# A change to a kernel

A Trainium2 kernel in raw Bass. Each change is traced through the code before it is run; then its result is given, and at the end why.

## The inputs

From the reference program:

~~~python
D_MODEL = 1024
BATCH = 1
SEQ = 256
DEPTH = 1
D_MIX = D_MODEL
D_CONF = D_MIX // 4
D_ATT = D_MIX // 4
D_SC = D_MIX // 4
D_POOL = D_MIX - D_CONF - D_ATT - D_SC
HEAD_DIM = 64
N_ATT_HEADS = D_ATT // HEAD_DIM
CONF_KERNEL = 31
SC_KERNEL = 3
POOL_WINDOWS = (2, 4, 8, 16)
N_POOL_GROUPS = len(POOL_WINDOWS)
POOL_GROUP_DIM = D_POOL // N_POOL_GROUPS
D_FF = 4 * D_MODEL
D_PLE = 256
Q_BLOCK = 128
EPS = 1e-6
SPLITS = (2 * D_CONF, D_ATT, D_ATT, D_ATT, N_ATT_HEADS, D_SC, D_SC, D_SC, D_POOL)
D_IN = sum(SPLITS)
SPLIT_IDX = tuple(int(s) for s in np.cumsum(SPLITS)[:-1])
DEPTH_2 = 2
N_EVEN = (DEPTH_2 + 1) // 2
N_ODD = DEPTH_2 // 2
ROPE_THETA = 10000.0
MLA_HEADS = 8
MLA_Q_LORA = 384
MLA_KV_LORA = 256
MLA_NOPE = 64
MLA_ROPE = 32
MLA_V = 64
DIFF_HEADS = 4
DIFF_HD = 64
DIFF_V = 2 * DIFF_HD
A_IN = MLA_Q_LORA + MLA_KV_LORA + MLA_ROPE + 2 * DIFF_HEADS * 2 * DIFF_HD + DIFF_HEADS * DIFF_V
A_MIX = MLA_HEADS * MLA_V + DIFF_HEADS * DIFF_V
SSM_HEADS = 8
def setup_inputs(seed=0):
    out = dict(first_inputs(seed))
    for name, value in second_inputs(seed + 1).items():
        if name != "x":
            out[name + "_2"] = value
    return out
def setup_inputs(seed=0):
    import zlib
    import numpy as np
    out = dict(_drawn_inputs(seed))
    spreads = {}
    factors = {'b_forget': 8.0,
     'conf_ln_g': 2.872,
     'conf_ln_b': 7.677,
     'pool_scale': 2.773,
     'g_ple_pre': 5.235,
     'a_q_norm_2': 8.0,
     'a_kv_norm_2': 8.0,
     'a_lq1_2': 5.757,
     'a_lk1_2': 200.0,
     'a_subln_2': 9.11,
     's_conv_b_2': 6.762,
     's_d_2': 200.0,
     's_norm_2': 39.65,
     'h_g_norm_2': 72.714,
     'h_lower_bound_2': 8.0,
     'norm_ffn_2': 5.936,
     'a_lq2_2': 5.433,
     'a_lk2_2': 4.901,
     's_dt_bias_2': 8.0,
     's_a_log_2': 8.0}
    for name, (base, spread) in spreads.items():
        noise = np.random.default_rng([zlib.crc32(name.encode()), seed]).standard_normal(out[name].shape)
        drawn = base * np.exp(spread * noise) if base else spread * noise
        out[name] = jnp.asarray(drawn.astype(out[name].dtype))
    for name, factor in factors.items():
        out[name] = (out[name] * factor).astype(out[name].dtype)
    return out
~~~

## The kernel

This version passes the check below. Parts that the changes do not touch are left out, as marked.

~~~python
from contextlib import ExitStack
import numpy as np
import concourse.bass as bass
from concourse import mybir
ALU = mybir.AluOpType
ACT = mybir.ActivationFunctionType
F32 = mybir.dt.float32
F32R = mybir.dt.float32r
BF16 = mybir.dt.bfloat16
I32 = mybir.dt.int32
AX = mybir.AxisListType.X
EPS = 1e-6
LAMBDA0 = 0.8 - 0.6 * float(np.exp(-0.3 * 0))
# ... lines 14 to 18 left out
TAPS = 31
C_ID, C_MA, C_MT, C_ONE, C_ROPE = 0, 128, 256, 384, 512
C_N = C_ROPE + 2 * 96
P_COLS = [("g_mix_pre", 8), ("dw", 2 * TAPS), ("ln_g", 2), ("ln_b", 2), ("sc", 6), ("pool_scale", 2), ("cw", 32), ("cb", 8),
          ("qn", 3), ("kvn", 2), ("subln", 1), ("s_norm", 4), ("g_norm", 1), ("lb0", 4), ("lb1", 4),
          ("bf", 1), ("dtb", 1), ("alog", 1), ("fq", 2), ("fk", 8), ("eps", 1), ("mhalf", 4), ("sel", 8)]
# ... lines 25 to 30 left out
STEPS = {
    "act_first": ("act_hs act_first_high act_forget_high act_forget_probs act_pool_out act_short_tap act_masks act_sigmoid act_q act_k act_v act_pool_v act_short_h act_pool_diff act_forget_exp "
                  "act_forget_turned act_forget_out act_conf_std act_conf_silu act_conf_out"),
    "act_attention": ("act_latent act_dq act_dk act_dv act_lambda act_q_latent act_k_latent act_v_latent act_qk_turned "
                      "act_exp act_map_turned act_latent_out act_back"),
# ... lines 36 to 41 left out
    "dve_attention": ("dve_rope_read dve_rope dve_latent dve_lambda dve_row_max dve_map_inverse dve_map_weight "
# ... lines 43 to 57 left out
    def up(self, name, *step):
        s, by = STEPS_OF.get(name, name), 16 if name.startswith("dma") else 1
        n = self.now.get(s, 0) + by
        self.now[s] = n
        assert self.value.setdefault((name, step), n) == n, (name, step)
        return self.semaphore(s), by
    def at(self, name, *step):
        return self.semaphore(STEPS_OF.get(name, name)), self.value[name, step] if self.filled else 1
# ... lines 66 to 76 left out
def program(nc, D, out):
    with ExitStack() as ctx:
# ... lines 79 to 86 left out
        up, at = tally.up, tally.at
# ... lines 88 to 115 left out
        st = sb("st", [128, 96])
# ... lines 117 to 119 left out
        def P(name, i=0, n=1):
            return prm[:, P_AT[name] + i:P_AT[name] + i + n]
# ... lines 122 to 153 left out
        sc.at = 9088
# ... lines 155 to 225 left out
        S = {}
# ... lines 227 to 248 left out
        S["aout"] = {i: krows(D["a_w_out_2"], 2 * i, 2) for i in (2, 3, 0, 1)}
# ... lines 250 to 260 left out
            return at("dve_lo", i)
        def raw_of(i):
            return raw[i % NRAW][:, 0:slots[i][1] * slots[i][2]]
        def high_of(i):
            return wh[:, i % NW, 0:slots[i][1] * slots[i][2]]
        def low_of(i):
            return wl[:, i % NW, 0:slots[i][1] * slots[i][2]]
        def turned_pair(i):
            return i % NW == NW - 1
        def place(i, j):
            k = (j - i) ^ turned_pair(i)
            return slice(256 * k, 256 * k + 256)
        GAIN_ROW = [None, D["g_mlp_pre"], D["g_ple_pre"], *(D[f"norm_{k}_{l}"] for l in range(2) for k in ("mix", "ffn"))]
        ROW = {1: rows[:, 0, :], 2: rows[:, 1, :], 3: rows[:, 0, :]}
        ROW_READY = {1: ("dma_row0", 0), 2: ("dma_row1", 0), 3: ("dma_row0", 1)}
        ACC = {1: ((6, 0), (7, 2)), 2: ((6, 0), (3, 1)), 3: ((7, 2), (3, 1)), 4: ((4, 2), (7, 3)), 5: ((7, 1), (0, 2)),
               6: ((5, 2), (7, 1)), 7: ((7, 6), (0, 2))}
        TURN = {0: ((0, 1), (2, 3)), 1: ((4, 5), (6, 0)), 2: ((7, 2), (4, 5)), 3: ((6, 0), (6, 0)), 4: ((1, 0), (4, 2)),
                5: ((6, 5), (6, 5)), 6: ((6, 0), (5, 2))}
        LAST = {1: S["out"][0], 2: DOWN["ff"][15], 3: S["gate"][3], 4: S["aout"][1], 5: DOWN["f0"][10], 6: S["sout"][3],
                7: DOWN["f1"][10]}
        def sums_ready(n, tb, half):
            return at("pe_slot", LAST[n]) if (tb, half) == (1, 1) else at("pe_sums", n, tb, half)
        HEADS = {"ff": 4, "f0": 2, "f1": 2}
        HEAD = {"ff": ((3, 1), (4, 5)), "f0": ((6, 5), (1, 0)), "f1": ((3, 4), (6, 0))}
        RING = {"ff": ((4, 5), (7, 2)), "f0": ((3, 4), (6, 5)), "f1": ((1, 5), (3, 4))}
        NORM = {"ff": 1, "f0": 4, "f1": 6}
# ... lines 288 to 294 stand in the diff
                    do[steps(i)[t - i]](i)
        LOGIT_BANK = (6, 2, 0, 4, 1, 2, 3, 5, 3, 7, 6, 3, 7, 5, 0, 1)
        TURN_BANK = {1: 0, 3: 2, 5: 4, 7: 2, 8: 4, 9: 1, 10: 3, 11: 4, 12: 6, 13: 0, 14: 5, 15: 0}
        MIX_BANK = {1: 1, 3: 2, 5: 5, 7: 6, 8: 0, 9: 1, 10: 2, 11: 5, 12: 6, 13: 1, 14: 6, 15: 5}
        BACK_BANK = {1: (1, 0), 3: (1, 0), 5: (4, 2), 7: (7, 3)}
        LEVEL_BANK = {0: (7, 7), 1: (2, 5), 2: (6, 0), 3: (2, 5), 4: (6, 0), 5: (3, 4), 6: (6, 0), 7: (3, 4), 8: (6, 0)}
        SEG_BANK = (3, 4, 3, 4, 3, 4, 3, 4)
        XBC_BANK = (2, 5, 6, 0)
        def tensor(e):
            def mm(o, a, b, start, stop):
                return e.matmul(o, a, b, start=start, stop=stop, skip_group_check=True)
            def mm3(o, a, al, b, bl, start, stop):
                mm(o, a, b, start, False)
                mm(o, al, b, False, False)
                return mm(o, a, bl, False, stop)
            def turn(o, x):
                return e.transpose(o, x, C(C_ID))
            def weight(i):
                return [y.rearrange("p (k n) -> p k n", k=slots[i][1]) for y in (high_of(i), low_of(i))]
            def feat(i, o):
                wH, wL = weight(i)
                kt, nt = slots[i][1], slots[i][2] // 128
                e.wait_ge(*at("act_high", i))
                for t in range(nt):
                    c, y = slice(128 * t, 128 * t + 128), o[:, 256 * t:256 * t + 256]
                    for x in (xh, xl):
                        for k in range(kt):
# ... lines 322 to 401 left out
            def norm_turn(n, tb):
                for c in range(2):
                    e.wait_ge(*(at("act_hs", n, c) if (n, tb) == (0, 1) else at("dve_hs", n, tb, c)))
                    for k in range(4):
                        d = turn(ps[TURN[n][tb][c]][:, 128 * k:128 * k + 128],
# ... lines 407 to 445 left out
            def logits(o, q_, k_):
# ... lines 447 to 451 left out
            def turn_map(o, p):
                for j in range(3):
                    d = turn(o[:, 128 * j:128 * j + 128], p[:, 128 * j:128 * j + 128])
                return d
            def first_mixer():
# ... lines 457 to 468 left out
                for n, (w, x) in enumerate(((wH, xh), (wH, xl), (wL, xh))):
                    for t in range(2):
                        if n == 0:
                            e.wait_ge(*(at("act_high", 0) if t else at("act_first_high")))
                        elif n == 2:
                            e.wait_ge(*(halves_ready(S["a"]) if t else at("dve_first_low")))
                        elif t == 0:
# ... lines 476 to 481 left out
                for n, (w, x) in enumerate(((wfr[0], xh), (wfr[0], xl), (wfr[1], xh))):
                    if n == 0:
                        e.wait_ge(*at("act_forget_high"))
                    elif n == 2:
# ... lines 486 to 507 left out
                def forget_logits(i):
                    e.wait_ge(*at("dve_forget_keys", i))
                    logits(ps[(6, 7, 1, 5)[i]], qm[:, i, :], kx[:, i, :]).then_inc(*up("pe_forget_logits", i))
# ... lines 511 to 594 left out
            def ffn(l):
# ... lines 596 to 604 left out
                def head_turn(tb, t0, m, b):
                    for k in range(m):
# ... lines 607 to 610 left out
                        d = turn(ps[b][:, 128 * k:128 * k + 128], SC[:, f:f + 128])
# ... lines 612 to 660 left out
                for j in range(head, n):
# ... lines 662 to 670 left out
                    else:
                        if j == head + 1:
                            e.wait_ge(*at("dve_head_low", l, 1, 6))
                        elif j > head:
# ... lines 675 to 684 left out
                    if j >= 3:
                        if j - 3 >= head:
                            e.wait_ge(*at("dve_hidden_low", l, j - 3))
                        elif gated:
# ... lines 689 to 737 left out
            def attention():
# ... lines 739 to 741 left out
                for i in range(4):
# ... lines 743 to 745 left out
                    if i == 1:
                        e.wait_ge(*at("dve_rope", "d", 1, 1))
                        for j in range(2):
                            for tb in range(2):
                                o = ps[((3, 7), (1, 2))[j][tb]]
                                for k in range(4):
                                    d = turn(o[:, 128 * k:128 * k + 128], roped[:, j, tb, 128 * k:128 * k + 128])
                                d.then_inc(*up("pe_roped", j, tb))
                def map_logits(i):
# ... lines 755 to 763 left out
                    elif i in (1, 9, 10):
                        pass
                    elif i in (4, 7):
                        e.wait_ge(*at("act_dv" if i == 4 else "act_v_latent", 1))
                    elif i == 13:
                        e.wait_ge(*at("dve_diff_out", 5, 1))
                    elif i in (14, 15):
                        e.wait_ge(*at("act_latent_out", i - 6))
                    elif i in (2, 3):
                        e.wait_ge(*at("dve_latent_x", 1, 1))
                    elif i == 6:
# ... lines 775 to 778 left out
                    if i < 8:
                        d = logits(o, dqm[:, i, :], dkT[:, i // 2, :])
                    else:
                        d = logits(o, qT[0:96, i - 8, :], kT2[0:96, i - 8, :])
                    d.then_inc(*up("pe_logits", i))
                def map_turn(i):
# ... lines 785 to 790 left out
                    elif i in (8, 15):
                        e.wait_ge(*at("act_map_turned", {8: 5, 15: 13}[i]))
                    elif i == 12:
                        e.wait_ge(*at("dve_diff_out", 7, 1))
                    elif i in (7, 9, 11):
                        e.wait_ge(*at("dve_diff_out", 3, 1) if i == 7 else at("act_back", {9: 3, 11: 5}[i], 0))
                    elif i == 14:
                        e.wait_ge(*at("act_latent_out", 11))
                    turn_map(ps[TURN_BANK[i]], Pm[:, i % 5, :]).then_inc(*up("pe_map_turned", i))
                def map_mix(i):
                    o = ps[MIX_BANK[i]]
                    e.wait_ge(*at("act_map_turned", i))
                    if i in (1, 5, 7, 13):
                        e.wait_ge(*at("act_exp", {1: 4, 5: 7, 7: 10, 13: 15}[i], 1))
                    elif i in (8, 10):
                        e.wait_ge(*at("act_back", {8: 3, 10: 5}[i], 1))
                    elif i == 11:
                        e.wait_ge(*at("act_exp", 13, 1))
                    elif i == 14:
                        e.wait_ge(*at("act_latent_out", 12))
                    if i < 8:
                        p, v = PT[:, 2, :], slice(64 * i - 64, 64 * i + 64)
                        mm(o[:, 0:128], p[:, 0:128], dvs[:, 0, v], True, True)
                        mm(o[:, 128:256], p[:, 128:256], dvs[:, 0, v], True, False)
                        d = mm(o[:, 128:256], p[:, 256:384], dvs[:, 1, v], False, True)
                    else:
                        p, v = PT[:, i % 2, :], slice(128 * ((i - 8) // 2), 128 * ((i - 8) // 2) + 128)
                        mm(o[:, 0:128], vm[:, 0, v], p[:, 0:128], True, True)
                        mm(o[:, 128:256], vm[:, 0, v], p[:, 128:256], True, False)
                        d = mm(o[:, 128:256], vm[:, 1, v], p[:, 256:384], False, True)
                    d.then_inc(*up("pe_mixed", i))
                def map_back(i):
                    if i == 1:
                        e.wait_ge(*at("act_qk_turned", 0, 0, 1))
                    elif i == 5:
                        e.wait_ge(*at("act_map_turned", 7))
                    elif i == 7:
                        e.wait_ge(*at("act_exp", 12, 1))
                        e.wait_ge(*at("act_map_turned", 10))
                    e.wait_ge(*at("dve_diff_out", i, 1))
                    for tb in range(2):
                        turn(ps[BACK_BANK[i][tb]][:, 0:128], on[:, i // 2 % 2, 128 * tb:128 * tb + 128]).then_inc(
                            *up("pe_back", i, tb))
                do = {"logits": map_logits, "turn": map_turn, "mix": map_mix, "back": map_back}
                e.wait_ge(*at("act_dk", 1))
                for i in range(2):
                    for tb in range(2):
                        tok(S["dv"][i], [(ps[(3, 1)[tb]][:, :], slice(0, 512))], tb, 4 * i, i == 0, i == 1)
                    tick(i, do)
                    if i == 0:
                        for tb in range(2):
                            for j, (x, m, b) in enumerate(((cqs, 3, (0, 7)[tb]), (cks, 2, (4, 5)[tb]))):
                                e.wait_ge(*at("dve_latent", tb, j))
                                for k in range(m):
                                    d = turn(ps[b][:, 128 * k:128 * k + 128], x[:, tb, 128 * k:128 * k + 128])
                                d.then_inc(*up("pe_latent_turned", tb, j))
                tick(2, do)
                tick(3, do)
                e.wait_ge(*at("dve_latent_low", 0, 1))
                e.wait_ge(*at("act_exp", 0, 1))
                for i in range(2):
                    if i == 1:
                        e.wait_ge(*at("act_dv", 0))
                    for tb in range(2):
                        tok(S["uq"][i], [(ps[((7, 5), (6, 3))[tb][i]][:, 0:384], slice(0, 384))], tb)
                    tick(4 + i, do)
# ... lines 857 to 869 left out
                tick(6, do)
# ... lines 871 to 875 left out
                for c in range(2):
                    for j, x in enumerate((qf, kf)):
                        for tb in range(2):
# ... lines 879 to 881 left out
                            for k in range(4):
                                d = turn(o[0:96, 128 * k:128 * k + 128], x[:, tb, 96 * (4 * c + k):96 * (4 * c + k) + 96])
                            d.then_inc(*up("pe_qk_turned", j, tb, c))
                    if c == 0:
                        tick(7, do)
                for t in range(8, 16):
                    tick(t, do)
                sl, order = S["aout"], (2, 3, 0, 1)
# ... lines 890 to 893 left out
                tick(16, do)
                e.wait_ge(*at("act_part_high", 4, 3, 0))
                project(4, sl, 3, 0, order, at("dve_mix2_low", 3, 0))
                for t in (17, 18, 19):
                    tick(t, do)
# ... lines 899 to 911 left out
            def recurrent():
# ... lines 913 to 922 left out
                for i in range(4):
                    if i == 1:
                        e.wait_ge(*at("dve_dt_cumulated"))
                        for tb in range(2):
                            d = turn(ps[0][:, 128 * tb:128 * tb + 128], T2[:, tokens(tb)])
# ... lines 928 to 931 left out
                def score(n, x, y):
                    for tb in range(2):
# ... lines 934 to 936 left out
                        elif n == 1:
                            e.wait_ge(*at("dve_cb", tb))
                        elif n == 2:
                            e.wait_ge(*at("dve_score", 8, tb))
                        elif n == 5:
                            e.wait_ge(*at("act_seg", 6 + tb))
                        elif n < 5:
# ... lines 944 to 999 left out
                def state_turn(tb):
                    e.wait_ge(*at("dve_state_out", tb))
                    for k in range(4):
                        d = turn(ps[(7, 1)[tb]][:, 128 * k:128 * k + 128], xs[:, tb, 128 * k:128 * k + 128])
                    d.then_inc(*up("pe_state_turned", tb))
                def gated_turn(tb):
                    e.wait_ge(*at("dve_gated_out", tb))
                    for k in range(4):
                        d = turn(ps[(3, 4)[tb]][:, 128 * k:128 * k + 128], ov[:, tb, 128 * k:128 * k + 128])
# ... lines 1009 to 1015 left out
                for tb in range(2):
                    for k in range(4):
                        d = turn(ps[(7, 1)[tb]][:, 128 * k:128 * k + 128], xb[:, k, tokens(tb)])
# ... lines 1019 to 1071 left out
        def scalar(e):
            squares = []
            def square(step, src, acc, scale):
                i, n = len(squares) % 2, src.shape[1]
                if len(squares) >= 2:
                    e.wait_ge(*at("act_square", *squares[-2]))
                squares.append(step)
                e.activation(junk[:, 512 * i:512 * i + n], src, ACT.Square, scale=scale, accum_out=acc).then_inc(
                    *up("act_square", *step))
# ... lines 1081 to 1100 left out
            def norm_squares(n, tb):
                for c in range(2):
# ... lines 1103 to 1106 left out
                    square(("norm", n, tb, c), h[:, tb, HALF[c]], st[:, 3 * tb + c:3 * tb + c + 1], 1.0 / 32)
# ... lines 1108 to 1116 left out
            def softplus(who, x, a, u, w, l, between=None):
# ... lines 1118 to 1120 left out
                e.activation(u, a, ACT.Exp, scale=-1.0).then_inc(*up("act_softplus", who, "exp"))
# ... lines 1122 to 1124 left out
                e.wait_ge(*at("act_square", *squares[-1]))
# ... lines 1126 to 1128 left out
                e.activation(w, l, ACT.Exp, scale=-1.0).then_inc(*up("act_softplus", who, "inverse"))
            def tap(k):
# ... lines 1131 to 1134 left out
                e.activation(cacc[:, 1, :] if k == 0 else tap_ring[:, k % 6, :], upad[:, 1, k:k + 256], ACT.Identity,
                             scale=P("dw", TAPS + k)).then_inc(*up("act_tap", k))
            def first_mixer():
                norm_squares(0, 0)
                norm_squares(0, 1)
                e.wait_ge(*at("pool_rstd", "norm", 0, 1))
                for c in range(2):
                    e.activation(hs[:, 1, HALF[c]], h[:, 1, HALF[c]], ACT.Identity, scale=st[:, 5:6]).then_inc(*up("act_hs", 0, c))
# ... lines 1143 to 1170 left out
                for i in range(2):
                    r = slice(64 * i, 64 * i + 64)
                    e.activation(qm.rearrange("p (t i) n -> p t i n", i=2)[r, :, i, :],
                                 ps[7][r, :].rearrange("p (t n) -> p t n", t=2), ACT.Copy, scale=0.125).then_inc(*up("act_q", i))
# ... lines 1175 to 1218 left out
                def forget_probs(i):
                    c = 64 + 6 * i
                    e.wait_ge(*at("dve_forget_inverse", i))
                    for q, (lo, hi) in enumerate(((0, 128), (128, 384))):
                        d = e.activation(Pf[:, i, lo:hi], Pf[:, i, lo:hi], ACT.Identity, scale=st[:, c + 4 + q:c + 5 + q])
# ... lines 1224 to 1233 left out
                for t in range(2):
                    e.activation(xf[:, 6 + t, :], ps[2][:, 256 * t:256 * t + 256], ACT.Identity, scale=P("pool_scale", t)).then_inc(
# ... lines 1236 to 1240 left out
                for t in range(2):
                    e.activation(scv[:, t, :], cpad[:, t, 0:256], ACT.Identity, scale=P("sc", 3 * t)).then_inc(
# ... lines 1243 to 1258 left out
                e.activation(sg[:, 0:256], ps[1][:, 0:256], ACT.Sqrt, bias=P("eps")).then_inc(*up("act_conf_std"))
# ... lines 1260 to 1262 left out
                for t in range(2):
                    e.activation(csq[:, t, :], cacc[:, t, :], ACT.Silu, scale=P("ln_g", t), bias=P("ln_b", t)).then_inc(
# ... lines 1265 to 1369 left out
            def attention():
# ... lines 1371 to 1373 left out
                for j in range(2):
                    for tb in range(2):
                        s, v = tokens(tb), ps[((3, 7), (1, 2))[j][tb]][:, :].rearrange("p (k n) -> p k n", k=4)
                        e.wait_ge(*at("pe_roped", j, tb))
                        if j == 0:
                            for i in range(2):
                                r = slice(64 * i, 64 * i + 64)
                                e.activation(dqm.rearrange("p (k i) n -> p k i n", i=2)[r, :, i, s], v[r], ACT.Copy,
                                             scale=0.125).then_inc(*up("act_dq", tb, i))
# ... lines 1383 to 1385 left out
                e.wait_ge(*at("dve_lambda", "dot", 1))
# ... lines 1387 to 1415 left out
                def map_out(i):
                    o = ps[MIX_BANK[i]]
                    e.wait_ge(*at("pe_mixed", i))
                    if i < 8:
# ... lines 1420 to 1422 left out
                        for tb in range(2):
                            square(("diff", i, tb), o[:, 128 * tb:128 * tb + 128], st[:, c + tb:c + tb + 1], 1.0)
# ... lines 1425 to 1427 left out
                def map_back(i):
                    for tb in range(2):
                        e.wait_ge(*at("pe_back", i, tb))
                        e.activation(xf[:, 4 + i // 2, tokens(tb)], ps[BACK_BANK[i][tb]][:, 0:128], ACT.Identity,
                                     scale=P("subln")).then_inc(*up("act_back", i, tb))
                do = {"exp": map_exp, "turn": map_turned, "mix": map_out, "back": map_back}
# ... lines 1434 to 1438 left out
                tick(1, do)
# ... lines 1440 to 1445 left out
                tick(2, do)
                highs(S["aout"][2])
                tick(3, do)
                for i in range(2):
# ... lines 1450 to 1456 left out
                    if i == 1:
                        highs(S["aout"][0])
                    tick(4 + i, do)
# ... lines 1460 to 1465 left out
                tick(6, do)
                for c in range(2):
                    for j, o in enumerate((qT, kT2)):
                        for tb in range(2):
                            e.wait_ge(*at("pe_qk_turned", j, tb, c))
                            e.activation(o[0:96, 4 * c:4 * c + 4, tokens(tb)],
                                         ps[((0, 7), (4, 6))[tb][j]][0:96, :].rearrange("p (k n) -> p k n", k=4),
                                         ACT.Copy, scale=1.0 if j else 96.0 ** -0.5).then_inc(*up("act_qk_turned", j, tb, c))
                    if c == 0:
                        tick(7, do)
                last = {x: do[x] for x in ("exp", "mix", "back")}
                for t in range(8, 16):
                    tick(t, {"turn": map_turned})
                    tick(t, last)
                    if t == 12:
                        for tb in range(2):
                            e.wait_ge(*at("act_back", 3, tb))
                            part_high(4, 6, tb, (4, 2, tb))
                    if t == 15:
                        for tb in range(2):
                            e.wait_ge(*at("act_back", 7, tb))
                            part_high(6, 8, tb, (4, 3, tb))
                highs(S["aout"][1])
                tick(16, do)
# ... lines 1490 to 1492 left out
                tick(17, do)
                tick(18, do)
                tick(19, do)
# ... lines 1496 to 1511 left out
            def recurrent():
                e.wait_ge(*at("dve_bound"))
                e.activation(st[:, 8:12], st[:, 12:16], ACT.Sigmoid).then_inc(*up("act_bound", 0))
                e.activation(st[:, 16:20], st[:, 12:16], ACT.Sigmoid, scale=-1.0).then_inc(*up("act_bound", 1))
# ... lines 1516 to 1533 left out
                e.activation(st[R, 61:62], P("alog")[R], ACT.Exp).then_inc(*up("act_rate"))
                softplus("dt", *(dr[R, i, :] for i in range(4)), junk[R, 0:256])
                for i in range(2):
# ... lines 1537 to 1539 left out
                    e.activation(hk[:, 2 * i:2 * i + 2, :], v, ACT.Sigmoid, scale=-1.0).then_inc(*up("act_keys", i))
# ... lines 1541 to 1543 left out
                def conv_silu(i):
                    for t in (2 * i, 2 * i + 1):
                        e.wait_ge(*at("dve_conv", t))
                        e.activation(xb[:, t, :], xb[:, t, :], ACT.Silu, bias=P("cb", t)).then_inc(*up("act_xb", t))
# ... lines 1548 to 1645 left out
            for tb in range(2):
                norm_squares(7, tb)
                e.wait_ge(*at("pool_rstd", "norm", 7, tb))
                e.wait_ge(*at("dve_final", tb, 1))
                e.activation(hs[:, tb, HALF[1]], hs[:, tb, HALF[1]], ACT.Identity, scale=st[:, 3 * tb + 2:3 * tb + 3]).then_inc(
                    *up("act_out", tb))
        def vector(e):
# ... lines 1653 to 1659 left out
            def low_half(i, half):
                n = slots[i][1] * slots[i][2] // 2
                c = slice(n * half, n * half + n)
                assert i == low[0]
                if half == 0:
                    e.wait_ge(*at("act_high", i))
                d = e.tensor_tensor(low_of(i)[:, c], raw_of(i)[:, c], high_of(i)[:, c].bitcast(F32), ALU.subtract)
                if half == 1:
                    d.then_inc(*up("dve_lo", i))
                    low[0] += 1
# ... lines 1670 to 1675 left out
            def norm_mean(n, tb):
                e.wait_ge(*at("act_square", "norm", n, tb, 1))
                e.tensor_scalar(st[:, 3 * tb + 2:3 * tb + 3], st[:, 3 * tb:3 * tb + 1], st[:, 3 * tb + 1:3 * tb + 2], EPS,
                                ALU.add, ALU.add).then_inc(*up("dve_mean", "norm", n, tb))
            def norm_scale(n, tb):
                e.wait_ge(*at("pool_rstd", "norm", n, tb))
# ... lines 1682 to 1693 left out
            def norm_columns(tb):
                for c in range(2):
                    e.wait_ge(*at("pe_turned", 0, tb, c))
                    gained(4 * c, 4, tb, TURN[0][tb][c], P("g_mix_pre", 4 * c, 4)).then_inc(*up("dve_xf", 0, tb, c))
# ... lines 1698 to 1703 left out
            def post_rows(n, tb, between=None):
# ... lines 1705 to 1712 left out
                e.wait_ge(*at("act_square", "post", n, tb, 1))
                e.tensor_scalar(r, st[:, 6 + 3 * tb:7 + 3 * tb], st[:, 7 + 3 * tb:8 + 3 * tb], EPS, ALU.add, ALU.add).then_inc(
                    *up("dve_mean", "post", n, tb))
# ... lines 1716 to 1720 left out
                e.wait_ge(*at("pool_rstd", "post", n, tb))
                for c in range(2):
                    e.wait_ge(*at("dve_post", n, tb, c))
                    e.scalar_tensor_tensor(h[:, tb, HALF[c]], hs[:, tb, HALF[c]], r, h[:, tb, HALF[c]], ALU.mult,
                                           ALU.add).then_inc(*up("dve_h", n, tb, c))
            def residual(n, tb):
                for c in range(2):
                    e.wait_ge(*sums_ready(n, tb, c))
                    e.tensor_tensor(h[:, tb, HALF[c]], h[:, tb, HALF[c]], ps[ACC[n][tb][c]][:, :], ALU.add).then_inc(
                        *up("dve_h", n, tb, c))
            def softplus(who, x, a, u, w, l, between=None):
                e.wait_ge(*at("act_softplus", who, "exp"))
                e.tensor_scalar(w, u, 1.0, None, ALU.add).then_inc(*up("dve_softplus", who, "1+u"))
                e.wait_ge(*at("dve_softplus", who, "1+u"))
                e.tensor_scalar(a, w, -1.0, None, ALU.add).then_inc(*up("dve_softplus", who, "kept"))
# ... lines 1736 to 1743 left out
                e.tensor_tensor(a, a, l, ALU.add).then_inc(*up("dve_softplus", who, "mended"))
                e.wait_ge(*at("dve_softplus", who, "mended"))
                e.scalar_tensor_tensor(x, x, 0.0, a, ALU.max, ALU.add).then_inc(*up("dve_softplus", who, "y"))
            QB = ((0, 128), (128, 384))
            def first_mixer():
                def taps(a, b):
                    for k in range(a, b):
                        o = codd if k % 2 else cacc[:, 0, :]
                        x, w = upad[:, 0, k:k + 256], P("dw", k)
# ... lines 1753 to 1756 left out
                        else:
                            e.wait_ge(*at("dve_tap", k - 2))
                            e.scalar_tensor_tensor(o, x, w, o, ALU.mult, ALU.add).then_inc(*up("dve_tap", k))
                def taps_sum():
                    e.wait_ge(*at("dve_tap", TAPS - 1))
                    e.tensor_tensor(cacc[:, 0, :], cacc[:, 0, :], codd, ALU.add).then_inc(*up("dve_tap", TAPS))
# ... lines 1763 to 1788 left out
                e.tensor_scalar(fx, ps[6][:, 0:256], P("bf"), -1.0, ALU.add, ALU.mult).then_inc(
# ... lines 1790 to 1800 left out
                e.tensor_tensor_scan(fa, fu, fx, 0.0, ALU.mult, ALU.add).then_inc(*up("dve_forget_sum"))
                e.wait_ge(*at("dve_forget_sum"))
                def forget_queries(i):
                    r = slice(64 - 64 * i, 128 - 64 * i)
                    e.tensor_scalar(qm.rearrange("p (t i) n -> p t i n", i=2)[r, :, i, :],
                                    ft[r, 1, :].unsqueeze(1).to_broadcast([64, 2, 256]), P("fq", 0)[r], P("fq", 1)[r], ALU.mult,
                                    ALU.add).then_inc(*up("dve_forget_queries", i))
                def forget_keys(i):
                    r = slice(64 - 64 * (i % 2), 128 - 64 * (i % 2))
                    e.tensor_scalar(kx[r, i, :], ft[r, 1, :], P("fk", 2 * i)[r], P("fk", 2 * i + 1)[r], ALU.mult,
                                    ALU.add).then_inc(*up("dve_forget_keys", i))
# ... lines 1812 to 1849 left out
                for k in (1, 2):
                    for t in range(2):
# ... lines 1852 to 1854 left out
                        e.scalar_tensor_tensor(scv[:, t, :], cpad[:, t, k:k + 256], P("sc", 3 * t + k), scv[:, t, :], ALU.mult,
                                               ALU.add).then_inc(*up("dve_short_tap", t, k))
# ... lines 1857 to 1887 left out
            def ffn(l):
# ... lines 1889 to 1910 left out
                def add_parts(j, which, x, banks):
                    e.wait_ge(*at("pe_slot", ups[j][which]))
                    for t in range(2):
                        e.tensor_reduce(x[:, j % 2, 256 * t:256 * t + 256], ps[banks[t]][:, :].rearrange("p (a b) -> p b a", a=2),
                                        AX, ALU.add).then_inc(*up("dve_sum", l, j, which, t))
# ... lines 1916 to 1964 left out
            def gate():
# ... lines 1966 to 1975 left out
                low_half(S["dq"][0], 0)
                norm_mean(3, 0)
                low_half(S["dq"][0], 1)
                norm_scale(3, 0)
                low_half(S["dq"][1], 0)
                norm_low(3, 0)
                post_rows(3, 1, lambda: low_half(S["dq"][1], 1))
# ... lines 1983 to 1986 left out
            def attention():
                ropes = []
                def rope(key, dst, src, tb, nh, half, a):
# ... lines 1990 to 2003 left out
                    e.tensor_tensor(dst[:, :, half:2 * half], u[2], u[3], ALU.add).then_inc(*up("dve_rope", *key))
# ... lines 2005 to 2012 left out
                for i in range(2):
                    if i == 1:
                        e.wait_ge(*at("dve_lambda", "dot", 0))
                    e.tensor_tensor(lam[:, 0:64], srow[:, 8 + 128 * i:72 + 128 * i], srow[:, 72 + 128 * i:136 + 128 * i],
                                    ALU.mult).then_inc(*up("dve_lambda", "products", i))
                    e.wait_ge(*at("dve_lambda", "products", i))
                    e.tensor_reduce(st[:, 48 + i:49 + i], lam[:, 0:64], AX, ALU.add).then_inc(*up("dve_lambda", "dot", i))
                lows(S["lat"][2] + 4)
                for tb in range(2):
                    for i, n in enumerate((384, 256)):
                        c = 36 + 4 * tb + 2 * i
                        e.wait_ge(*at("act_square", "latent", tb, i))
                        e.tensor_scalar(st[:, c + 1:c + 2], st[:, c:c + 1], 1.0 / n, EPS, ALU.mult, ALU.add).then_inc(
                            *up("dve_mean", "latent", tb, i))
                for tb in range(2):
                    for i, x in enumerate((cqs, cks)):
                        c = 36 + 4 * tb + 2 * i
                        e.wait_ge(*at("pool_rstd", "latent", tb, i))
                        e.tensor_scalar(x[:, tb, :], x[:, tb, :], st[:, c + 1:c + 2], None, ALU.mult).then_inc(
                            *up("dve_latent", tb, i))
                def lambda_weights():
                    e.wait_ge(*at("act_lambda"))
                    e.tensor_tensor(st[:, 52:53], st[:, 50:51], st[:, 51:52], ALU.subtract).then_inc(
                        *up("dve_lambda", "difference"))
                    e.wait_ge(*at("dve_lambda", "difference"))
                    e.tensor_scalar(st[:, 52:53], st[:, 52:53], LAMBDA0, None, ALU.add).then_inc(*up("dve_lambda", "lambda"))
                    e.wait_ge(*at("dve_lambda", "lambda"))
                    e.scalar_tensor_tensor(st[:, 53:54], st[:, 52:53], -1.0, st[:, 52:53], ALU.mult, ALU.max).then_inc(
                        *up("dve_lambda", "abs"))
                    e.wait_ge(*at("dve_lambda", "abs"))
                    e.tensor_scalar(st[:, 53:54], st[:, 53:54], 1.0, None, ALU.max).then_inc(*up("dve_lambda", "bound"))
                    e.wait_ge(*at("dve_lambda", "bound"))
                    e.reciprocal(st[:, 54:55], st[:, 53:54]).then_inc(*up("dve_lambda", "inverse"))
                    e.wait_ge(*at("dve_lambda", "inverse"))
                    e.scalar_tensor_tensor(st[:, 55:56], st[:, 52:53], -1.0, st[:, 54:55], ALU.mult, ALU.mult).then_inc(
                        *up("dve_lambda", "weight"))
                    e.scalar_tensor_tensor(st[:, 56:57], st[:, 54:55], EPS, st[:, 54:55], ALU.mult, ALU.mult).then_inc(
                        *up("dve_lambda", "floor"))
                def map_max(i):
                    c = 64 + 6 * (i % 5)
                    e.wait_ge(*at("pe_logits", i))
                    for q, (lo, hi) in enumerate(QB):
                        e.tensor_reduce(st[:, c + q:c + q + 1], ps[LOGIT_BANK[i]][:, lo:hi], AX, ALU.max, negate=True).then_inc(
                            *up("dve_row_max", i, q))
                def map_scale(i):
                    rc, p = st[:, 64 + 6 * (i % 5) + 4:64 + 6 * (i % 5) + 6], Pm[:, i % 5, :]
                    e.wait_ge(*at("act_exp", i, 1))
                    sums = st[:, 64 + 6 * (i % 5) + 2:64 + 6 * (i % 5) + 4]
                    if i < 8:
                        if i == 0:
                            e.wait_ge(*at("dve_lambda", "floor"))
                        e.reciprocal(rc, sums).then_inc(*up("dve_map_weight", i))
                        e.wait_ge(*at("dve_map_weight", i))
                        e.tensor_scalar(rc, rc, st[:, 54 + i % 2:55 + i % 2], None, ALU.mult).then_inc(*up("dve_map_inverse", i))
                    else:
                        e.reciprocal(rc, sums).then_inc(*up("dve_map_inverse", i))
                    e.wait_ge(*at("dve_map_inverse", i))
                    if i < 8 and i % 2:
                        e.wait_ge(*at("dve_map", i - 1))
                        for q, (lo, hi) in enumerate(QB):
                            y = p[:, lo:hi]
                            e.scalar_tensor_tensor(y, y, rc[:, q:q + 1], Pm[:, (i - 1) % 5, lo:hi], ALU.mult, ALU.add).then_inc(
                                *up("dve_map_diff", i, q))
# ... lines 2076 to 2096 stand in the diff
                        gained(3 * j, 3 - j, tb, ((0, 7), (4, 5))[j][tb], P("kvn", 0, 2) if j else P("qn", 0, 3)).then_inc(
                            *up("dve_latent_x", tb, j))
                tick(1, do)
                for tb in range(2):
                    e.wait_ge(*at("act_part_high", "latent", 0, tb))
                    low_part(0, 3, tb).then_inc(*up("dve_latent_low", 0, tb))
                lows(S["uq"][1])
                lambda_weights()
                for tb in range(2):
                    rope(("k", tb), krr[:, tb, :].unsqueeze(1), krs[:, tb, :].unsqueeze(1), tb, 1, 16, C_ROPE)
                    e.wait_ge(*at("dve_rope", "k", tb))
                    e.tensor_copy(kf[:, tb, :].rearrange("p (a b) -> p a b", a=8)[:, :, 64:96],
                                  krr[:, tb, :].unsqueeze(1).to_broadcast([128, 8, 32])).then_inc(*up("dve_k_rope", tb))
                for tb in range(2):
                    e.wait_ge(*at("act_part_high", "latent", 1, tb))
                    low_part(3, 5, tb).then_inc(*up("dve_latent_low", 1, tb))
                tick(2, do)
                lows(S["ukv"])
                tick(3, do)
                tick(4, do)
                for i in range(2):
                    for tb in range(2):
                        v = ps[((7, 5), (6, 3))[tb][i]][:, 0:384].rearrange("p (a b) -> p a b", a=4)
                        o = qf[:, tb, 384 * i:384 * i + 384].rearrange("p (a b) -> p a b", a=4)
                        e.wait_ge(*at("act_q_latent", i, tb))
                        rope(("q", i, tb), o[:, :, 64:96], v[:, :, 64:96], tb, 4, 16, C_ROPE)
                tick(5, do)
                lows(S["aout"][2])
# ... lines 2125 to 2129 left out
                tick(6, do)
                for t in range(7, 16):
                    tick(t, do)
                    if t == 13:
                        mix_low(2)
                low_half(S["aout"][3], 1)
                mix_low(3)
                tick(16, do)
                low_half(S["aout"][0], 0)
                tick(17, do)
                low_half(S["aout"][0], 1)
                mix_low(0)
                lows(S["aout"][1])
                tick(18, do)
                tick(19, do)
# ... lines 2145 to 2155 left out
            def between():
                e.tensor_tensor(st[:, 12:16], P("lb1", 0, 4), P("lb0", 0, 4), ALU.subtract).then_inc(*up("dve_bound"))
# ... lines 2158 to 2166 left out
            def recurrent():
# ... lines 2168 to 2173 left out
                e.tensor_scalar(dr[R, 0, :], ps[0][R, 0:256], P("dtb")[R], None, ALU.add).then_inc(
# ... lines 2175 to 2184 left out
                e.tensor_tensor_scan(T2[R, :], dr[R, 2, :], dr[R, 1, :], 0.0, ALU.mult, ALU.add).then_inc(*up("dve_dt_sum"))
# ... lines 2186 to 2188 left out
                for i in range(2):
                    for t in (2 * i, 2 * i + 1):
                        e.wait_ge(*at("act_forget", i))
                        e.tensor_scalar(G[:, t, :], G[:, t, :], st[:, 16 + t:17 + t], st[:, 8 + t:9 + t], ALU.mult,
                                        ALU.add).then_inc(*up("dve_forget_gate", t))
# ... lines 2194 to 2201 left out
                def conv(i):
                    e.wait_ge(*at("act_xbc", i))
                    both = (2 * i, 2 * i + 1)
                    for t in both:
                        e.tensor_scalar(xb[:, t, :], xf[:, t, :], P("cw", 4 * t + 3), None, ALU.mult).then_inc(
                            *up("dve_conv_tap", t, 3))
                    for k in (2, 1, 0):
                        for t in both:
                            e.wait_ge(*at("dve_conv_tap", t, k + 1))
                            e.scalar_tensor_tensor(xb[:, t, 3 - k:256], xf[:, t, 0:253 + k], P("cw", 4 * t + k),
                                                   xb[:, t, 3 - k:256], ALU.mult, ALU.add).then_inc(
# ... lines 2213 to 2215 left out
                for t in range(4):
                    e.tensor_tensor_scan(G[:, t, :], ones, lg[:, t, :], 0.0, ALU.mult, ALU.add).then_inc(*up("dve_decay_sum", t))
# ... lines 2218 to 2265 left out
                def state_gated(tb):
# ... lines 2267 to 2272 left out
                    e.tensor_tensor(y, y, ps[(7, 1)[tb]][:, :], ALU.add).then_inc(*up("dve_state_sum", tb))
# ... lines 2274 to 2276 left out
                def state_mean(tb):
                    e.wait_ge(*at("act_square", "state", tb, 1))
                    e.tensor_scalar(st[:, 4 + 2 * tb:6 + 2 * tb], st[:, 2 * tb:2 * tb + 2], 1.0 / 256, EPS, ALU.mult,
                                    ALU.add).then_inc(*up("dve_mean", "state", tb))
                def state_out(tb):
                    y = xs[:, tb, :].rearrange("p (a b) -> p a b", a=2)
                    e.wait_ge(*at("pool_rstd", "state", tb))
                    e.tensor_tensor(y, y, st[:, 4 + 2 * tb:6 + 2 * tb].unsqueeze(2).to_broadcast([128, 2, 256]),
                                    ALU.mult).then_inc(*up("dve_state_out", tb))
                def state_columns(tb):
                    e.wait_ge(*at("pe_state_turned", tb))
                    gained(0, 4, tb, (7, 1)[tb], P("s_norm", 0, 4)).then_inc(*up("dve_mix3_x", 0, tb))
# ... lines 2289 to 2291 left out
                def gated_mean(tb):
                    e.wait_ge(*at("act_gated_square", tb))
                    e.tensor_reduce(st[:, 20 + 4 * tb:24 + 4 * tb], ov[:, tb, :].rearrange("p (a b) -> p a b", a=4), AX,
                                    ALU.add).then_inc(*up("dve_gated_sum", tb))
                    e.wait_ge(*at("dve_gated_sum", tb))
                    e.tensor_scalar(st[:, 28 + 4 * tb:32 + 4 * tb], st[:, 20 + 4 * tb:24 + 4 * tb], 1.0 / 128, EPS, ALU.mult,
                                    ALU.add).then_inc(*up("dve_mean", "gated", tb))
                def gated_out(tb):
                    e.wait_ge(*at("pool_rstd", "gated", tb))
# ... lines 2301 to 2307 left out
                def gated_columns(tb):
                    e.wait_ge(*at("pe_gated_turned", tb))
                    gained(4, 4, tb, (3, 4)[tb], P("g_norm").to_broadcast([128, 4])).then_inc(*up("dve_mix3_x", 1, tb))
# ... lines 2311 to 2375 left out
            for tb in range(2):
                residual(7, tb)
                e.wait_ge(*at("act_square", "norm", 7, tb, 1))
                r = st[:, 3 * tb + 2:3 * tb + 3]
                e.tensor_scalar(r, st[:, 3 * tb:3 * tb + 1], st[:, 3 * tb + 1:3 * tb + 2], EPS, ALU.add, ALU.add).then_inc(
                    *up("dve_mean", "norm", 7, tb))
# ... lines 2382 to 2385 left out
                e.wait_ge(*at("pool_rstd", "norm", 7, tb))
                e.wait_ge(*at("dve_final", tb, 0))
                e.tensor_scalar(hs[:, tb, HALF[0]], hs[:, tb, HALF[0]], r, None, ALU.mult).then_inc(*up("dve_out", tb))
        def gpsimd(e):
            def rstd(x, *step):
                e.wait_ge(*at("dve_mean", *step))
                e.tensor_tensor(x, x, P("mhalf", 0, x.shape[1]), ALU.pow).then_inc(*up("pool_rstd", *step))
            def norm_rstd(n, tb):
                rstd(st[:, 3 * tb + 2:3 * tb + 3], "norm", n, tb)
            def post_rstd(n, tb):
                rstd(st[:, 8 + 3 * tb:9 + 3 * tb], "post", n, tb)
# ... lines 2397 to 2420 left out
            for k in range(1, TAPS):
                e.wait_ge(*at("act_tap", k))
                if k > 1:
                    e.wait_ge(*at("pool_tap", k - 1))
                e.tensor_tensor(cacc[:, 1, :], cacc[:, 1, :], tap_ring[:, k % 6, :], ALU.add).then_inc(*up("pool_tap", k))
            for tb in range(2):
                post_rstd(1, tb)
                norm_rstd(1, tb)
            e.wait_ge(*at("dve_post", 1, 1, 1))
            e.dma_start(rows[:, 0, :], D["g_ple_post"].partition_broadcast(128)).then_inc(*up("dma_row0", 1))
            e.wait_ge(*at("dve_hs", 1, 1, 1))
            gain_row(3)
            e.dma_start(pT, D["pT"].rearrange("(k p) n -> p k n", p=128)).then_inc(*up("dma_pT"))
            e.memset(wdt_h[:, 64:184].bitcast(F32), 0.0)
            e.memset(wdt_l[:, 64:184].bitcast(F32), 0.0).then_inc(*up("pool_zero_dt_pad"))
            e.tensor_copy(sel[:, :, :], P("sel", 0, 8).unsqueeze(2).to_broadcast([128, 8, 128])).then_inc(*up("pool_sel"))
            e.memset(T3[:, :], 0.0).then_inc(*up("pool_zero_pieces"))
            e.wait_ge(*at("dve_hidden_low", "ff", 15))
            e.memset(dqm, 0.0).then_inc(*up("pool_zero_q"))
            for tb in range(2):
                post_rstd(2, tb)
                norm_rstd(2, tb)
            e.wait_ge(*at("dve_hs", 2, 1, 1))
            gain_row(4)
            for tb in range(2):
                post_rstd(3, tb)
                norm_rstd(3, tb)
            for tb in range(2):
                for i in range(2):
# ... lines 2450 to 2457 stand in the diff
                if n == 4:
                    e.wait_ge(*at("dve_hs", 4, 1, 1))
                    gain_row(5)
                    gain_row(6)
            e.memset(T2, 0.0).then_inc(*up("pool_zero_dt"))
            e.dma_start(wdt, D["s_w_in_2"][:, 1536:1544].rearrange("(k p) n -> p k n", p=128)).then_inc(*up("dma_wdt"))
            e.dma_start(hm, D["hmask"]).then_inc(*up("dma_hm"))
            R = slice(0, 8)
            e.wait_ge(*at("pool_zero_pieces"))
            e.wait_ge(*at("dve_dt_sum"))
            e.tensor_copy(T3[R, :], T2[R, :]).then_inc(*up("pool_seg_high"))
            e.wait_ge(*at("pool_seg_high"))
            e.tensor_tensor(rest[R, :], T2[R, :], T3[R, :], ALU.subtract).then_inc(*up("pool_seg_left"))
            e.wait_ge(*at("pool_seg_left"))
            e.tensor_copy(middle[R, :], rest[R, :]).then_inc(*up("pool_seg_middle"))
            e.wait_ge(*at("pool_seg_middle"))
            e.tensor_tensor(rest[R, :], rest[R, :], middle[R, :], ALU.subtract).then_inc(*up("pool_seg_rest"))
            def part(n):
                m = 128 if n == 0 else LEVELS[n - 1]
                g3, d3 = (x.rearrange("p (b m) -> p b m", m=2 * m) for x in (G.rearrange("p a b -> p (a b)"), Dd[:, n % 2, :]))
                ref = g3[:, :, m - 1:m].to_broadcast([128, 1024 // (2 * m), m])
                if n >= 2:
                    e.wait_ge(*at("dve_weighed", max(1, n - 2)))
                e.tensor_tensor(d3[:, :, 0:m], ref, g3[:, :, 0:m], ALU.subtract)
                e.tensor_tensor(d3[:, :, m:2 * m], g3[:, :, m:2 * m], ref, ALU.subtract).then_inc(*up("pool_parted", n))
            e.wait_ge(*at("dve_decay_sum", 3))
            part(0)
# ... lines 2485 to 2493 left out
            for tb in range(2):
                rstd(st[:, 4 + 2 * tb:6 + 2 * tb], "state", tb)
            for tb in range(2):
                rstd(st[:, 28 + 4 * tb:32 + 4 * tb], "gated", tb)
# ... lines 2498 to 2542 left out
    for dim, at in ((32, 0), (64, 32)):
# ... lines 2544 to 2562 left out
def kernel(**inputs):
# ... lines 2564 to 2593 left out
    prm[:, P_AT["mhalf"]:P_AT["mhalf"] + 4] = -0.5
# ... lines 2595 to 2614 left out
~~~

## The check

Each version is built for the chip and then run in the instruction-level simulator with its race detector on. The run must end, and the outputs must be finite and agree with the reference within bounds. A version can fail by a data race, a semaphore race, a deadlock, NaN or inf, wrong values, a read of memory that it has not written, or a refusal by the build. The simulator fills memory that was never written with NaN and refuses most reads of bytes that still belong to an earlier tile.

## Change 1, to the kernel above

~~~diff
--- before.py
+++ after.py
@@ -288,7 +288,7 @@
         def steps(i):
             if i >= 8:
                 return ("logits", "exp", "scale", "turn", "mix")
-            return ("logits", "exp", "scale") + (("sub", "turn", "mix", "norm", "back") if i % 2 else ())
+            return ("logits", "exp", "scale") + (("", "turn", "mix", "norm", "", "back") if i % 2 else ())
         def tick(t, do):
             for i in range(15, -1, -1):
                 if 0 <= t - i < len(steps(i)) and steps(i)[t - i] in do:
@@ -2076,21 +2076,16 @@
                     else:
                         e.tensor_scalar(p[:, 0:128], p[:, 0:128], rc[:, 0:1], None, ALU.mult)
                         e.tensor_scalar(p[:, 128:384], p[:, 128:384], rc[:, 1:2], None, ALU.mult).then_inc(*up("dve_map", i))
-                def map_mean(i):
-                    if i < 8:
-                        c = 58 + 3 * (i // 2 % 2)
-                        if i == 3:
-                            low_half(S["aout"][3], 0)
-                        e.wait_ge(*at("act_square", "diff", i, 1))
-                        e.tensor_scalar(st[:, c:c + 2], st[:, c:c + 2], 1.0 / 128, st[:, 56:57], ALU.mult, ALU.add).then_inc(
-                            *up("dve_mean", "diff", i))
+                def map_low(i):
+                    if i == 3:
+                        low_half(S["aout"][3], 0)
                 def map_norm(i):
                     c = 58 + 3 * (i // 2 % 2)
                     e.wait_ge(*at("pool_rstd", "diff", i))
                     for tb in range(2):
                         e.tensor_scalar(on[:, i // 2 % 2, tokens(tb)], ps[MIX_BANK[i]][:, tokens(tb)], st[:, c + tb:c + tb + 1],
                                         1.0 - LAMBDA0, ALU.mult, ALU.mult).then_inc(*up("dve_diff_out", i, tb))
-                do = {"exp": map_max, "scale": map_scale, "mix": map_mean, "norm": map_norm}
+                do = {"exp": map_max, "scale": map_scale, "mix": map_low, "norm": map_norm}
                 for tb in range(2):
                     for j in range(2):
                         e.wait_ge(*at("pe_latent_turned", tb, j))
@@ -2450,8 +2445,13 @@
                     c = 37 + 4 * tb + 2 * i
                     rstd(st[:, c:c + 1], "latent", tb, i)
             for i in (1, 3, 5, 7):
-                c = 58 + 3 * (i // 2 % 2)
-                rstd(st[:, c:c + 2], "diff", i)
+                x = st[:, 58 + 3 * (i // 2 % 2):60 + 3 * (i // 2 % 2)]
+                if i == 1:
+                    e.wait_ge(*at("dve_lambda", "floor"))
+                e.wait_ge(*at("act_square", "diff", i, 1))
+                e.tensor_scalar(x, x, 1.0 / 128, st[:, 56:57], ALU.mult, ALU.add).then_inc(*up("pool_diff_mean", i))
+                e.wait_ge(*at("pool_diff_mean", i))
+                e.tensor_tensor(x, x, P("mhalf", 0, 2), ALU.pow).then_inc(*up("pool_rstd", "diff", i))
             for n in (4, 5):
                 for tb in range(2):
                     norm_rstd(n, tb)
~~~

### Trace

1. Hunks, in order.
 - `steps(i)`, odd i < 8: `("sub", "turn", "mix", "norm", "back")` becomes `("", "turn", "mix", "norm", "", "back")`. Turn, mix and norm keep positions 4, 5, 6; back moves from 7 to 8 on PE and ACT. Touches BACK_BANK, `on` and `xf`.
 - DVE `map_mean` becomes `map_low`: the wait on `act_square`, the mean on `st[:, c:c+2]` and `dve_mean "diff"` go; the `low_half` at i = 3 stays.
 - `do` maps "mix" to `map_low`.
 - GpSimd: for i in (1, 3, 5, 7) the mean is now computed there, with a new step `pool_diff_mean`, then the pow and `pool_rstd`.

2. Names in the schedule. PE's `do` has logits, turn, mix, back; ACT's has exp, turn, mix, back; DVE's has exp, scale, mix, norm. Neither "sub" nor "" is a key, so both are empty places. For i = 7, back falls at tick 15, and ticks run to 19, so no step is dropped.

3. Are the new GpSimd operands legal and written? `x = st[:, 58+...:60+...]` is fp32 in SBUF, and `st[:, 56:57]` is a [128, 1] scalar. Nothing is in PSUM, which the Trainium skill's GPSIMD page forbids to this engine. The sums come from `square(("diff", i, tb), ..., st[:, c + tb:...])`, and `e.wait_ge(*at("act_square", "diff", i, 1))` waits for the second. The floor is written under `up("dve_lambda", "floor")`, awaited at i = 1. The in-place pair mean then pow is separated by `e.wait_ge(*at("pool_diff_mean", i))`. These reads are closed.

4. Does reuse of columns 58:60 and 61:63 still hold? i = 5 reuses the columns of i = 1. ACT's square 5 follows `pe_mixed 5` (tick 10), and PE issued back 1 at tick 9 after `e.wait_ge(*at("dve_diff_out", i, 1))`. So DVE's norm 1 has finished reading. For i = 7, mix 7 at tick 12 follows back 3 at tick 11 in the same way. Closed.

5. Is `on` overwritten before the delayed transpose reads it? Slot 0 is rewritten by norm 5, which waits for pool_rstd 5, then square 5, then `pe_mixed 5` at tick 10, after PE's back 1 at tick 9. Slot 1: norm 7 depends on mix 7 at tick 12, after back 3 at tick 11. The TensorE page states that matmuls complete in program order, so this closes.

6. Does the delay make a cycle? PE back now stands at ticks 9, 11, 13, 15.
 - PE `map_turn(9)` and `map_mix(8)` at tick 12 wait on act_back 3, which ACT does at tick 11.
 - `map_turn(11)` and `map_mix(10)` at tick 14 wait on act_back 5, ACT tick 13.
 - back 7 at tick 15 waits on act_exp 12 and act_map_turned 10, both ACT tick 13.
 - ACT's t == 12 waits on act_back 3 (tick 11). Its t == 15 waits on act_back 7, after `tick(t, last)` in that same pass.
 No cycle appears in the printed waits.

7. Bank reuse between back 1 and back 3. BACK_BANK is (1, 0) for both. PE writes `ps[1][:, 0:128]` and `ps[0][:, 0:128]` for i = 1, and ACT reads them in `map_back(1)`, incrementing `act_back`. PE's back 3 writes the same bytes. What makes PE wait for act_back 1? `map_back(3)` itself is printed in full: none of its branches takes i = 3, leaving only dve_diff_out(3, 1).
 That goes back through pool_rstd 3 to act_square diff 3, done by ACT in tick 8 (mix at position 5).

8. Old order, to find the line that closed it. ACT's back 1 stood in tick 8. In tick 9 ACT ran `tick(t, {"turn": map_turned})` with turn 5. PE's `map_mix(5)`, tick 10, has `e.wait_ge(*at("act_map_turned", i))`. ACT is strict FIFO, and act_back precedes that increment on the engine, so the wait covered act_back 1 before PE's back 3 later in tick 10 (i runs downwards, 5 before 3).

9. New order. ACT, tick 8: exp 7, mix 3. Tick 9: first `tick(t, {"turn": map_turned})` gives act_map_turned 5; then `tick(t, last)` gives exp 8 (i = 8), then back 1 (i = 1, position 8). Tick 10: exp 9, mix 5. Thus act_back 1 comes after act_map_turned 5 and after act_exp 8.
 PE, tick 9: logits 9, turn 5, back 1. Tick 10: logits 10 (`elif i in (1, 9, 10): pass`), mix 5. Tick 11: logits 11, turn 8, turn 7, back 3.

10. Each PE wait between back 1 and back 3.
 - mix 5: act_map_turned 5 and act_exp(7, 1), both before back 1 on ACT.
 - turn 8: `{8: 5, 15: 13}` gives act_map_turned 5 again. Its input map comes from DVE's scale 8, which waits act_exp(8, 1), still before back 1.
 - turn 7: dve_diff_out(3, 1), which goes back to ACT tick 8; its map needs act_exp 7.
 - back 3: dve_diff_out(3, 1) again.
 - logits 11: its branch is left out. Its bank is 3, last held by logits 8, whose reader on ACT is exp 8; a wait for that does not reach back 1.

11. Could the DVE or GpSimd path carry act_back 1 indirectly? DVE ticks 9 and 10 wait on pe_logits 8 and 9, act_exp 7 and 8, and pool_rstd 3. GpSimd's diff 3 waits on act_square and on its own `pool_diff_mean`. None waits on act_back. So ACT's reads of banks 1 and 0 for i = 1 are unordered with PE's writes for i = 3. The pacing (two PE ticks later) is no ordering. The PSUM page counts a TensorE write against a ScalarE read in one bank and quadrant as a collision.

12. Remaining banks. back 5 uses (4, 2): act_map_turned 7 follows turn 8 on ACT (8 before 7 in the tick), so both earlier users are read. turn 11 and mix 10 wait on act_back 5. back 7 uses (7, 3) and waits act_exp 12 and act_map_turned 10. Output-projection waits on banks 7 and 3 are partly left out and stay undecided.

13. Weighing. The GpSimd move is sound as printed. The delayed back loses the incidental ordering of step 8, because ACT now issues back 1 after turn 5 of the same tick. The fault is an unordered pair on banks 1 and 0, present on any timing for a detector that follows semaphores; wrong numbers would be only a possible consequence. The one reservation is the unprinted branch for logits 11. The forecast is a data race.

Verdict before the run: it fails with a data race (chance of passing: 10 in 100).

### Result

The version failed with a data race.

~~~text
PsumBankConflict: PSUM bank conflict (core 0): PE WRITE(ps1) and the earlier Activation READ(ps1) both use PSUM bank 1, partitions 0-31, and nothing orders them: the earlier instruction is Activation instruction #312 and engine PE is only synchronized with Activation instructions through #311.
Prior Instruction I-6770 : ACT Activation wait:S[pe_attention]>=32 out=[dt.float32@xf_set+1024:[[2048, 128], [1, 128]]] in=[dt.float32@ps1_set:[[512, 128], [1, 128]], 0, dt.float32@prm_set+127:[[167, 128], [1, 1]], 0] func=ActivationFunctionType.Identity  update:S[act_attention]++1
Current Instruction I-2751 :  PE Matmult wait:S[dve_attention]>=95 out=[dt.float32@ps1_set:[[512, 128], [1, 128]]] in=[dt.float32@cst_set:[[704, 128], [1, 128]], dt.float32@hs_set+1408:[[2048, 128], [1, 128]]] start_tensor_calc=True stop_tensor_calc=True is_transpose=True tile_size=(128, 128) tile_position=(0, 0)  update:S[pe_attention]++1
~~~

## Trying a fix

Steps 7 to 11 found it. Activation #312 is `map_back(1)` reading `ps1` into `xf_set+1024`. PE's `map_back(3)` waits only for dve_attention 95 and knows Activation through #311. PE needs `act_back` (1, 1), which covers both banks 1 and 0.

~~~diff
--- before.py
+++ after.py
@@ -823,4 +823,6 @@
                     if i == 1:
                         e.wait_ge(*at("act_qk_turned", 0, 0, 1))
+                    elif i == 3:
+                        e.wait_ge(*at("act_back", 1, 1))
                     elif i == 5:
                         e.wait_ge(*at("act_map_turned", 7))
~~~

ACT runs both halves of back 1 in order, so waiting for `act_back` (1, 1) orders the reads of banks 1 and 0 before back 3. No cycle follows: ACT reaches it in tick 9, PE waits in tick 11. Backs 5 and 7 have printed waits covering their banks. The remaining risk is the output projection, whose waits on banks 7 and 3 are partly left out and which this race may have hidden; it is likely ordered. Chance of passing: 88 in 100.

The patched version passed the check.

The run confirms that no conflict remains in the simulator, on these banks or in the output projection that the forecast left as likely ordered over left-out lines; the patched version was not run on a chip. The patch cures the fault. Its wait for both halves stands before the tb 0 transpose, which needs only `act_back` (1, 0), so that transpose waits for one increment more than it needs. The move to GpSimd and the later back stay.

## Why change 1 failed

The rule: accesses by two engines to one PSUM bank and 32-partition quadrant must be ordered, so a TensorE write there must be ordered after an earlier read on another engine. Program order on each engine alone, or a distance in ticks, does not supply that. It comes from the PSUM page of the Trainium skill.

Before the change, these lines were protected by `map_mix(5)`: its wait for `act_map_turned` 5 also covered ACT's earlier back 1. A chip is exposed too: a TensorE write and a ScalarE read on one bank and quadrant at once raise `PSUM_COLLISION`, and if the ScalarE read came after the write, the write would have overwritten data not yet read (not run).

The trace in hindsight. The forecast of the trace, a data race, was right. Steps 8 to 10 decided it, and they hold: the old cover through `act_map_turned` 5, and its loss once back 1 comes after turn 5 and exp 8 on ACT. Step 10's logits 11 rested on a left-out branch; the message settles that it supplies no cover. Step 12 left the projection waits on banks 7 and 3 open; the patched version passed with only the i == 3 wait added, so the simulator met no conflict there.

To carry over. When a stage of a software pipeline is moved to another tick, find for each PSUM bank it uses which wait covered the previous reader, and check that this reader still precedes that wait's increment on its engine, or that another wait covers it.
